# A change to a kernel

A Trainium2 kernel in raw Bass. Each change is traced through the code before it is run; then its result is given, and at the end why.

## The inputs

From the reference program:

~~~python
D_MODEL = 1024
BATCH = 1
SEQ = 2048
DEPTH = 1
D_MIX = D_MODEL
D_HYENA = D_MIX // 2
D_POOL = D_MIX - D_HYENA
HYENA_ORDER = 2
SHORT_CONV = 3
FILTER_EMB = 33
FILTER_HIDDEN = 64
FILTER_INNER = 2
DECAY_TARGET = 1e-2
FAST_DECAY_PCT = 0.3
SLOW_DECAY_PCT = 1.5
POOL_WINDOWS = (2, 4, 8, 16)
N_POOL_GROUPS = len(POOL_WINDOWS)
POOL_GROUP = D_POOL // N_POOL_GROUPS
D_HY_STREAMS = (HYENA_ORDER + 1) * D_HYENA
D_IN_PROJ = D_HY_STREAMS + D_HYENA + 2 * D_POOL
DEEPNORM_ALPHA = (2.0 * DEPTH) ** 0.25
DEEPNORM_BETA = (8.0 * DEPTH) ** -0.25
LN_EPS = 1e-5
kernel_name = "hybrid_hyena_pool_adaln_deepnorm_encoder"
_drawn_inputs = setup_inputs
def setup_inputs(seed: int = 0) -> dict:
    key = jax.random.key(seed)
    ks = jax.random.split(key, 21)
    f32 = jnp.float32
    def nrm(k, shape, scale):
        return jax.random.normal(k, shape, f32) * scale
    n = DEPTH
    return {
        "x": nrm(ks[0], (BATCH, SEQ, D_MODEL), 1.0),
        "c": nrm(ks[1], (BATCH, D_MODEL), 1.0),
        "w_ada": nrm(ks[2], (n, D_MODEL, 3 * D_MODEL), 0.5 * D_MODEL ** -0.5),
        "b_ada": nrm(ks[3], (n, 3 * D_MODEL), 0.02),
        "w_in": nrm(ks[4], (n, D_MODEL, D_IN_PROJ), D_MODEL ** -0.5),
        "b_in": nrm(ks[5], (n, D_IN_PROJ), 0.02),
        "conv_w": nrm(ks[6], (n, SHORT_CONV, D_HY_STREAMS), SHORT_CONV ** -0.5),
        "conv_b": nrm(ks[7], (n, D_HY_STREAMS), 0.02),
        "filt_w1": nrm(ks[8], (n, FILTER_EMB, FILTER_HIDDEN), FILTER_EMB ** -0.5),
        "filt_b1": nrm(ks[9], (n, FILTER_HIDDEN), 0.1),
        "filt_w_inner": nrm(ks[10], (n, FILTER_INNER, FILTER_HIDDEN, FILTER_HIDDEN), FILTER_HIDDEN ** -0.5),
        "filt_b_inner": nrm(ks[11], (n, FILTER_INNER, FILTER_HIDDEN), 0.1),
        "filt_w_out": nrm(ks[12], (n, FILTER_HIDDEN, HYENA_ORDER * 2 * D_HYENA),
                          FILTER_HIDDEN ** -0.5 * (SEQ / 8.0) ** -0.5),
        "filt_freq": 1.0 + nrm(ks[13], (n, FILTER_HIDDEN), 0.1),
        "hyena_bias": nrm(ks[14], (n, HYENA_ORDER, D_HYENA), 1.0),
        "pool_w": nrm(ks[15], (n, N_POOL_GROUPS, POOL_GROUP, POOL_GROUP), POOL_GROUP ** -0.5),
        "pool_scale": 1.0 + nrm(ks[16], (n, D_POOL), 0.1),
        "w_out": nrm(ks[17], (n, D_MIX, D_MODEL), D_MIX ** -0.5 * DEEPNORM_BETA),
        "b_out": nrm(ks[18], (n, D_MODEL), 0.02),
        "ln_g": 1.0 + nrm(ks[19], (n, D_MODEL), 0.05),
        "ln_b": nrm(ks[20], (n, D_MODEL), 0.02),
    }
def setup_inputs(seed=0):
    import zlib
    import numpy as np
    out = dict(_drawn_inputs(seed))
    spreads = {}
    factors = {'b_in': 3.832, 'pool_scale': 8.0, 'b_out': 8.0, 'ln_b': 2.95}
    for name, (base, spread) in spreads.items():
        noise = np.random.default_rng([zlib.crc32(name.encode()), seed]).standard_normal(out[name].shape)
        drawn = base * np.exp(spread * noise) if base else spread * noise
        out[name] = jnp.asarray(drawn.astype(out[name].dtype))
    for name, factor in factors.items():
        out[name] = (out[name] * factor).astype(out[name].dtype)
    return out
~~~

## The kernel

This version passes the check below. Parts that the changes do not touch are left out, as marked.

~~~python
from contextlib import ExitStack
import math
import numpy as np
import concourse.bass as bass
from concourse import mybir
F32 = mybir.dt.float32
F32R = mybir.dt.float32r
ALU = mybir.AluOpType
ACT = mybir.ActivationFunctionType
P = 128
D = 1024
L = 2048
DH = 512
NF = 2 * L
KT = D // P
PROJ = 3 * DH + DH + 2 * DH
EMB, HID = 33, 64
GS = L // P
GF = NF // P
NU = 16
CH = 512
# ... lines 22 to 25 left out
PAD = 8
# ... lines 27 to 30 left out
def _hilo(a, axis):
    hi = _round12(a)
    lo = _round12(np.asarray(a, np.float64) - hi)
    return np.ascontiguousarray(np.stack([hi, lo], axis=axis))
def shape_tables():
# ... lines 36 to 47 left out
    w1s = _hilo(parts[0], 2)
    w1f = _hilo(np.stack(parts, 2), 3)
# ... lines 50 to 53 left out
    iw1 = _hilo(back, 3)
# ... lines 55 to 57 left out
    gen = np.block([[c, -s], [s, c]])
# ... lines 59 to 61 left out
    first = np.zeros((P, P))
    first[0:64, 0:32], first[0:64, 64:96] = np.cos(a0), -np.sin(a0)
    first[0:64, 64] = 1.0 - 2.0 * (n % 2)
    first[64:128, 32:64], first[64:128, 96:128] = np.cos(a32), -np.sin(a32)
    first_inv = first.T.copy()
    first_inv[0] *= 0.5
    first_inv[64] *= 0.5
    at_row = np.array([64 * i + 32 * (t2 // 16 % 2) + 16 * (t2 // 32) + t2 % 16 for i in range(2) for t2 in range(64)])
    side_by_side = np.array([2 * r + i for i in range(2) for r in range(64)])
    def of_filter(a):
        out = np.zeros_like(a)
# ... lines 73 to 88 stand in the diff
    bands = (EMB - 1) // 2
    w = f32(2.0 * math.pi / L) * np.arange(L, dtype=f32)[:, None]
    f = np.linspace(1e-4, bands - 1, bands, dtype=f32)[None, :]
    fw = (f * w).astype(np.float64)
    z = np.concatenate([t, np.cos(fw), -np.sin(fw)], axis=-1).astype(f32)
# ... lines 94 to 97 left out
    z2 = np.concatenate([grouped(z).reshape(L, EMB).T, grouped(z[::-1]).reshape(L, EMB).T], 0)
    dec = np.stack([grouped(dec), grouped(dec[::-1])], 2)
    edge = np.ones((4, 2, PAD))
    for gi, win in enumerate(WINDOWS):
        h = win // 2
        for i in range(h):
            edge[gi, 0, i] = win / (i + h)
        for i in range(h - 1):
            edge[gi, 1, PAD - 1 - i] = win / (1 + i + h)
# ... lines 107 to 114 stand in the diff
def laid_out(given):
    return {"t_xt": np.ascontiguousarray(given["x"][0].T),
            "t_win": np.ascontiguousarray(given["w_in"][0].reshape(KT, P, PROJ // P, P).transpose(2, 1, 0, 3))}
def mm3(nc, out, w, m, start, stop):
    nc.tensor.matmul(out, w[0], m[0], start=start, stop=False, skip_group_check=True)
    nc.tensor.matmul(out, w[0], m[1], start=False, stop=False, skip_group_check=True)
    return nc.tensor.matmul(out, w[1], m[0], start=False, stop=stop, skip_group_check=True)
def f32(ap):
    return ap.bitcast(F32)
def plain(eng, sem, value):
    eng.wait_ge(sem, value)
def after(eng, sem, count):
    if not (isinstance(count, int) and count <= 0):
        eng.wait_ge(sem, count)
U = 4
# ... lines 130 to 132 left out
def pipeline(eng, units, steps, peel=(0,)):
    bodies = units // U
    steps = [step if len(step) == 3 else (*step, 2) for step in steps]
    first = max(1, *(-(-(lag + start) // U) for _, lag, start in steps))
# ... lines 137 to 153 left out
class Scope:
# ... lines 155 to 163 left out
    def sb(self, name, shape, dt=F32):
        return self.ctx.enter_context(self.nc.sbuf_tensor(f"{self.tag}_{name}", shape, dt))
    def ps(self, name, shape):
        return self.ctx.enter_context(self.nc.psum_tensor(f"{self.tag}_{name}", shape, F32))
    def sem(self, name):
        self.semaphores.append(self.nc.alloc_semaphore(f"{self.tag}_{name}"))
        return self.semaphores[-1]
    def sems(self, name, n=2):
        return [self.sem(f"{name}{i}") for i in range(n)]
    def block(self):
        return self.ctx.enter_context(self.nc.Block())
def front(nc, t, hfil, wfil, tabs, scale1, shift, rows):
# ... lines 176 to 180 left out
    with Scope(nc, "net") as s:
# ... lines 182 to 200 left out
        zeroed, loaded, step, split_hi, split_lo, copied = (
            s.sem(n) for n in ("zeroed", "loaded", "step", "split_hi", "split_lo", "copied"))
        lin_done, arg_done, turn_done, fold_done, sin_done = (
            s.sems(n) for n in ("lin_done", "arg_done", "turn_done", "fold_done", "sin_done"))
        w_in, g_in = s.sems("w_in", KT), s.sems("g_in")
        wraw_in, whi_done, wlo_done = (s.sem(n) for n in ("wraw_in", "whi_done", "wlo_done"))
        c_loaded, b_loaded, silu_done, acc_done, sum_done, cols_done, gate_done, prod_done, rows_out = (
            s.sem(n) for n in ("c_loaded", "b_loaded", "silu_done", "acc_done", "sum_done", "cols_done",
# ... lines 209 to 212 left out
        def _(sp):
            sp.dma_start(feat[0:2 * EMB, :], t["t_z"][:, :]).then_inc(loaded, 16)
            with nc.allow_non_contiguous_dma(reason="columns of small vectors"):
                for half in range(2):
                    hs = slice(64 * half, 64 * half + 64)
                    for c, src in ((0, t["filt_b1"]), (3, t["filt_freq"])):
                        sp.dma_start(cols[hs, c:c + 1], src.rearrange("o p -> p o")).then_inc(loaded, 16)
                    sp.dma_start(cols[hs, 1:3], t["filt_b_inner"][0, :, :].rearrange("i p -> p i")).then_inc(loaded, 16)
            sp.wait_ge(zeroed, 1)
            for half in range(2):
                hs = slice(64 * half, 64 * half + 64)
# ... lines 224 to 230 left out
            wsrc = t["w_ada"][0, :, :].rearrange("(k p) n -> p k n", p=P)
            for q in range(2):
                cols_q = slice(2 * D + q * CH, 2 * D + (q + 1) * CH)
                sp.dma_start(wa[:, :, cols_q], wsrc[:, :, cols_q]).then_inc(g_in[q], 16)
            with nc.allow_non_contiguous_dma(reason="columns of small vectors"):
# ... lines 236 to 248 stand in the diff
            pool.wait_ge(zeroed, 1)
            nc.gpsimd.memset(ones[:, :], 1.0).then_inc(zeroed, 1)
            pool.wait_ge(whi_done, 1)
            nc.gpsimd.tensor_tensor(wfil[:, 1, :, :], wraw[:, :, :], f32(wfil[:, 0, :, :]),
                                    ALU.subtract).then_inc(wlo_done, 1)
            pool.wait_ge(wlo_done, 1)
        @block.tensor
        def _(pe):
            def layer_product(layer):
                src, k = (feat, 2 * EMB) if layer == 0 else (h[:, :, :].rearrange("p a b -> p (a b)"), P)
                for a in range(2):
                    if layer:
                        pe.wait_ge(sin_done[a], layer)
                    for c in range(2 * a, 2 * a + 2):
                        mm = nc.tensor.matmul(ps[:, c, :], wl[0:k, layer, :], src[0:k, c * CH:(c + 1) * CH],
                                              start=True, stop=True)
                    mm.then_inc(lin_done[a], 1)
            def gate_product(q):
                pe.wait_ge(g_in[q], 16)
                for k in range(KT):
                    mm = nc.tensor.matmul(ps_gate[0:1, q, :], c_silu[:, k:k + 1],
                                          wa[:, k, 2 * D + q * CH:2 * D + (q + 1) * CH], start=k == 0, stop=k == KT - 1)
                mm.then_inc(sum_done, 1)
# ... lines 272 to 280 left out
            for j in range(16):
                mm = nc.tensor.matmul(ps_cols[:, j:j + 1], acc[:, j * P:(j + 1) * P], ones[:, :], start=True, stop=True,
                                      skip_group_check=True)
            mm.then_inc(sum_done, 1)
        @block.vector
        def _(dve):
            def weigh(k):
                dve.wait_ge(w_in[k], 16)
                if k == 0:
                    dve.wait_ge(silu_done, 1)
                    nc.vector.tensor_scalar(acc[:, :], wa[:, 0, 0:2 * D], c_silu[:, 0:1], None,
                                            ALU.mult).then_inc(acc_done, 1)
                else:
                    dve.wait_ge(acc_done, k)
                    nc.vector.scalar_tensor_tensor(out=acc[:, :], in0=wa[:, k, 0:2 * D], scalar=c_silu[:, k:k + 1],
                                                   in1=acc[:, :], op0=ALU.mult, op1=ALU.add).then_inc(acc_done, 1)
            n = 0
            for layer in range(3):
                for a in range(2):
# ... lines 300 to 302 left out
                    nc.vector.tensor_scalar(arg[:, a, :], psf[:, a, :], cols[:, layer:layer + 1], cols[:, 3:4],
                                            ALU.add, ALU.mult).then_inc(arg_done[a], 1)
                weigh(3 * layer)
                for a in range(2):
                    dve.wait_ge(turn_done[a], 2 * layer + 2)
                    for c in (C1, C2):
                        nc.vector.scalar_tensor_tensor(out=arg[:, a, :], in0=turn[:, a, :], scalar=-c,
                                                       in1=arg[:, a, :], op0=ALU.mult, op1=ALU.add).then_inc(step, 1)
# ... lines 311 to 356 left out
        for step, lag in steps:
# ... lines 358 to 363 left out
def filter_stage1(nc, t, tabs, hfil, wfil, kseq):
    with Scope(nc, "fs1") as s:
        e0 = s.sb("e0", [1, P])
        bias = s.sb("bias", [1, 2, DH])
        tab = [s.sb(f"tab{b}", [P, 2, 2, P], F32R) for b in range(3)]
        dec = [s.sb(f"dec{b}", [P, 2, DH]) for b in range(3)]
        kf = [s.sb(f"k{b}", [P, 2, DH]) for b in range(3)]
# ... lines 371 to 379 left out
        stored = s.sems("stored", 4)
        block = s.block()
        N = 2 * GS
        @block.sync
        def _(sp):
# ... lines 385 to 394 left out
            def store(n):
                sp.wait_ge(evac_done[n % 2], n // 2 + 1)
                sp.dma_start(group_rows(kseq[n % 2], n // 2), xo[n % 4][:, :, :]).then_inc(stored[n % 4], 16)
# ... lines 398 to 408 left out
        def _(pe):
            def gen(n):
# ... lines 411 to 413 left out
                for part, (a, b) in enumerate(((0, 0), (0, 1), (1, 0))):
                    for h in range(2):
                        hs = slice(64 * h, 64 * h + 64)
                        mm = nc.tensor.matmul(gen_ps[r][:, h, :], hfil[hs, a, g, :], wfil[hs, b, o, :],
                                              start=part == 0, stop=part == 2 and (g > 0 or h == 1), skip_group_check=True)
                if g == 0:
                    mm = nc.tensor.matmul(gen_ps[r][:, 0, :], e0[:, :], bias[0:1, o, :], start=False, stop=True,
                                          skip_group_check=True)
                mm.then_inc(gen_done[r], 1)
            def stage1(n):
# ... lines 424 to 427 left out
                for h in range(2):
                    for part, (a, m) in enumerate(((0, khi), (0, klo), (1, khi))):
                        for jj in range(2):
                            js = slice(64 * jj, 64 * jj + 64)
                            mm = nc.tensor.matmul(s1_ps[r][:, jj, :], tab[g % 3][js, h, a, :], m[r3][js, h, :],
                                                  start=h == 0 and part == 0, stop=h == 1 and part == 2,
                                                  skip_group_check=True)
# ... lines 435 to 463 left out
            def evac(n):
                act.wait_ge(s1_done[n % 2], n // 2 + 1)
                after(act, stored[n % 4], 16 * (n // 4))
                nc.scalar.activation(xo[n % 4][:, :, :], s1_ps[n % 2][:, :, :], ACT.Copy).then_inc(evac_done[n % 2], 1)
# ... lines 468 to 511 left out
        n, c, b, bank = q // 4, q % 4, q // 4 % 2, q % 2
# ... lines 513 to 535 left out
    def conv(self, dve, n, step, count, done, parts=1):
# ... lines 537 to 539 left out
        rows = [[self.row[:, PAD - 1 + i:PAD - 1 + i + L].rearrange("p (a j g) -> p j a g", j=parts, g=L // 32 // parts)[:, j]
                 for j in range(parts)] for i in range(3)]
# ... lines 542 to 556 left out
        self.nc, self.pj, self.first, self.base = nc, pj, first, base
# ... lines 558 to 571 left out
        j, use = part % 2, 2 * i + part // 2
# ... lines 573 to 576 left out
        src = self.pj.cv[:, 0:L].rearrange("p (q g) -> p g q", g=GS)
# ... lines 578 to 580 left out
    def read(self, act, i, part):
        j, use = part % 2, 2 * i + part // 2
        act.wait_ge(self.tr_done[j], use + 1)
        after(act, self.st_stored[j], 16 * use)
        self.nc.scalar.activation(self.st[j][:, :, :], self.px[j][:, :], ACT.Copy).then_inc(self.tr_read[j], 1)
    def store(self, sp, vx, i, part):
        j, use = part % 2, 2 * i + part // 2
        sp.wait_ge(self.tr_read[j], use + 1)
        col = P * (self.base + i)
        sp.dma_start(vx[:, 4 * part:4 * part + 4, col:col + P], self.st[j][:, :, :]).then_inc(self.st_stored[j], 16)
# ... lines 591 to 595 left out
        self.nc, self.pj, self.first, self.base = nc, pj, first, base
# ... lines 597 to 607 left out
        q, b, use = 4 * (self.first + 2 * i + 1) + c, c % 2, 2 * i + c // 2
# ... lines 609 to 620 left out
    def store(self, sp, g2, i, c):
        b, use = c % 2, 2 * i + c // 2
        sp.wait_ge(self.g2_done[b], use + 1)
        cols = slice(c * CH, (c + 1) * CH)
        sp.dma_start(g2[self.base + i, :, cols], self.pj.cv[:, cols]).then_inc(self.g2_stored, 16)
# ... lines 626 to 630 left out
def values_and_filters(nc, t, tabs, pj, scale1, shift, kseq, kfreq, vx):
    with Scope(nc, "p1") as s:
        tn = Turned(nc, s, pj, 0, 0)
        xt = [s.sb(f"xt{b}", [P, 2, CH]) for b in range(2)]
        xt += [pj.cv[:, 2 * b * CH:2 * (b + 1) * CH].rearrange("p (a c) -> p a c", a=2) for b in range(2)]
        gen = s.sb("gen", [P, 2, P], F32R)
        first = s.sb("first", [P, 2, P], F32R)
        a = [s.sb(f"a{b}", [P, 2, DH]) for b in range(3)]
        ahi = [s.sb(f"ahi{b}", [P, 2, DH], F32R) for b in range(2)]
        alo = [s.sb(f"alo{b}", [P, 2, DH], F32R) for b in range(2)]
        out = [s.sb(f"out{b}", [P, 2, DH]) for b in range(3)]
        ps = [s.ps(f"ps{b}", [P, 2, CH]) for b in range(2)]
        tabs_in, copied = s.sem("tabs_in"), s.sem("copied")
        xt_in, u_done, uhi_done, ulo_done = (s.sems(n, 4) for n in ("xt_in", "u_done", "uhi_done", "ulo_done"))
        a_in, stored = s.sems("a_in", 3), s.sems("stored", 3)
# ... lines 646 to 648 left out
        N = 2 * NU
# ... lines 650 to 652 left out
        turn_at = {step + 1 + part: (i, part) for step, i in conv_at.items() for part in range(4)}
        S = N + 7
# ... lines 655 to 666 left out
            def store(n):
                sp.wait_ge(even_out[n % 2], n // 2 + 1)
                sp.wait_ge(odd_out[n % 2], n // 2 + 1)
                sp.dma_start(pair_rows(kfreq[n // NU], n % NU), out[n % 3][:, :, :]).then_inc(stored[n % 3], 16)
# ... lines 671 to 745 left out
        def _(act):
# ... lines 747 to 755 left out
            def evac(n):
                act.wait_ge(mm_done[n % 2], n // 2 + 1)
                after(act, stored[n % 3], 16 * (n // 3))
                nc.scalar.activation(out[n % 3][:, 0, :], ps[n % 2][:, 0, :], ACT.Copy).then_inc(even_out[n % 2], 1)
# ... lines 760 to 776 left out
        def _(dve):
# ... lines 778 to 797 left out
            def evac(n):
                dve.wait_ge(mm_done[n % 2], n // 2 + 1)
                after(dve, stored[n % 3], 16 * (n // 3))
                nc.vector.tensor_copy(out[n % 3][:, 1, :], ps[n % 2][:, 1, :]).then_inc(odd_out[n % 2], 1)
# ... lines 802 to 816 left out
def signal_stage1(nc, tabs, pj, vx, xseq, g2):
    with Scope(nc, "p2") as s:
# ... lines 819 to 822 left out
        tab = [s.sb(f"tab{b}", [P, 2, P], F32R) for b in range(3)]
        xo = [s.sb(f"xo{b}", [P, 2, DH]) for b in range(3)]
        ps = [s.ps(f"ps{b}", [P, 2, CH]) for b in range(2)]
        z_in, tab_in, stored = (s.sems(n, 3) for n in ("z_in", "tab_in", "stored"))
        hi_done, lo_done, mm_done, out0, out1 = (s.sems(n) for n in ("hi_done", "lo_done", "mm_done", "out0", "out1"))
        block = s.block()
        first = 16
        S = GS + 6
        chunk_at = {2 * c + 1: c for c in range(8)}
        @block.sync
        def _(sp):
# ... lines 834 to 839 left out
            def store(n):
                sp.wait_ge(out0[n % 2], n // 2 + 1)
                sp.wait_ge(out1[n % 2], n // 2 + 1)
                sp.dma_start(group_rows(xseq, n), xo[n % 3][:, :, :]).then_inc(stored[n % 3], 16)
# ... lines 844 to 856 left out
            for b in range(3):
                sp.wait_ge(stored[b], 16 * len(range(b, GS, 3)))
# ... lines 859 to 866 left out
        def _(pe):
            def unit(n):
# ... lines 869 to 873 left out
                for part, (w, m) in enumerate(((0, zhi), (0, zlo), (1, zhi))):
                    for jj in range(2):
                        js = slice(64 * jj, 64 * jj + 64)
                        mm = nc.tensor.matmul(ps[r][:, jj, :], tab[n % 3][js, w, :], m[r][js, :],
                                              start=part == 0, stop=part == 2, skip_group_check=True)
                mm.then_inc(mm_done[r], 1)
# ... lines 880 to 886 left out
        def _(act):
            def high(n):
                act.wait_ge(z_in[n % 3], 16 * (n // 3) + 16)
                after(act, mm_done[n % 2], n // 2)
                nc.scalar.activation(zhi[n % 2][:, :], z[n % 3][:, :], ACT.Copy).then_inc(hi_done[n % 2], 1)
            def evac(n):
                act.wait_ge(mm_done[n % 2], n // 2 + 1)
                after(act, stored[n % 3], 16 * (n // 3))
                nc.scalar.activation(xo[n % 3][:, 0, :], ps[n % 2][:, 0, :], ACT.Copy).then_inc(out0[n % 2], 1)
# ... lines 896 to 907 left out
        def _(dve):
            def low(n):
                dve.wait_ge(hi_done[n % 2], n // 2 + 1)
                after(dve, mm_done[n % 2], n // 2)
                nc.vector.tensor_tensor(zlo[n % 2][:, :], z[n % 3][:, :], f32(zhi[n % 2][:, :]),
                                        ALU.subtract).then_inc(lo_done[n % 2], 1)
            def evac(n):
                dve.wait_ge(mm_done[n % 2], n // 2 + 1)
                after(dve, stored[n % 3], 16 * (n // 3))
                nc.vector.tensor_copy(xo[n % 3][:, 1, :], ps[n % 2][:, 1, :]).then_inc(out1[n % 2], 1)
            for step in range(S):
                if step < GS:
                    low(step)
                if 0 <= step - 2 < GS:
                    evac(step - 2)
                c = due(chunk_at, step - 2)
                if c is not None and c == 3:
                    gt.conv(dve, 0)
                if c is not None and c >= 4:
                    gt.gate(dve, 0, c - 4)
def spectrum_product(nc, tag, tabs, t, pj, xseq, kfreq, bseq, first, vx=None, g2=None):
# ... lines 929 to 952 stand in the diff
        conv_at = {4 * i + 5: i for i in range(4)}
        turn_at = {4 * i + 6 + part // 2: i for i in range(4) for part in (0, 2)}
        @block.sync
        def _(sp):
            def load_a(n):
# ... lines 958 to 989 stand in the diff
                    if step - 2 in turn_at:
                        i = turn_at[step - 2]
                        for part in range(4):
                            if 4 * i + 6 + part // 2 == step - 2:
                                tn.store(sp, vx, i, part)
                if gt and 0 <= step - 3 < 16 and (step - 3) % 8 >= 4:
                    gt.store(sp, g2, (step - 3) // 8, (step - 3) % 4)
            sp.wait_ge(stored, 16 * NU)
            if tn:
                tn.finish(sp, 4)
            if gt:
                gt.finish(sp, 2)
        @block.gpsimd
# ... lines 1003 to 1041 stand in the diff
                    fwd(step)
                if step < 16:
                    pj.half_chunk(pe, q0 + step, 0)
                if 0 <= step - 1 < NU:
                    inv(step - 1)
                if step < 16:
                    pj.half_chunk(pe, q0 + step, 1)
                if tn and step in turn_at:
                    i = turn_at[step]
                    for part in range(4):
                        if 4 * i + 6 + part // 2 == step:
                            tn.turn(pe, i, part)
# ... lines 1054 to 1082 stand in the diff
                        tn.to_row(act, c // 4, c % 4)
                    elif c % 8 < 4:
# ... lines 1085 to 1117 stand in the diff
                if gt and 0 <= c < 16:
                    if c % 8 == 3:
# ... lines 1120 to 1129 stand in the diff
        x = [s.sb(f"x{b}", [P, 2, DH]) for b in range(2)]
        xhi = s.sb("xhi", [P, 2, DH], F32R)
        xlo = s.sb("xlo", [P, 2, DH], F32R)
        x1 = [s.sb(f"x1{b}", [P, DH]) for b in range(2)]
        z = [s.sb(f"z{b}", [P, DH]) for b in range(2)]
# ... lines 1135 to 1141 left out
        xhi_done, xlo_done = s.sem("xhi_done"), s.sem("xlo_done")
        x_in, x1_in, itab_in, ftab_in, inv_done, z_done, zhi_done, zlo_done, fwd_done, out0, out1, stored = (
            s.sems(n) for n in ("x_in", "x1_in", "itab_in", "ftab_in", "inv_done", "z_done", "zhi_done", "zlo_done",
                                "fwd_done", "out0", "out1", "stored"))
        block = s.block()
        q0 = 40
        S = GS + 7
        chunk_at = {2 * c + 1: c for c in range(8)}
        @block.sync
        def _(sp):
            def load_inv(n):
                if n < GS:
# ... lines 1154 to 1157 left out
                    sp.dma_start(f32(itab[r][:, :, :, :]), tabs["iw1"][n, :, :, :, :]).then_inc(itab_in[r], 16)
                    after(sp, z_done[r], n // 2)
                    sp.dma_start(x1[r][:, :], vx[:, n, DH:2 * DH]).then_inc(x1_in[r], 16)
            def load_fwd(n):
                if n < GS:
                    r = n % 2
                    after(sp, fwd_done[r], n // 2)
                    sp.dma_start(f32(ftab[r][:, :, :]), tabs["w1s"][n, :, :, :]).then_inc(ftab_in[r], 16)
            def store(n):
                r, used = n % 2, n // 2
                sp.wait_ge(out0[r], used + 1)
                sp.wait_ge(out1[r], used + 1)
                sp.dma_start(group_rows(xseq, n), xo[r][:, :, :]).then_inc(stored[r], 16)
# ... lines 1171 to 1187 left out
            for b in range(2):
                sp.wait_ge(stored[b], 16 * GS // 2)
            gt.finish(sp, 1)
        @block.gpsimd
        def _(pool):
            def zlow(n):
# ... lines 1194 to 1196 left out
                nc.gpsimd.tensor_tensor(zlo[r][:, :], z[r][:, :], f32(zhi[r][:, :]),
                                        ALU.subtract).then_inc(zlo_done[r], 1)
# ... lines 1199 to 1205 left out
        def _(pe):
            def inv(n):
# ... lines 1208 to 1211 left out
                for m in range(2):
                    mm = mm3(nc, z_ps[r][:, :], (itab[r][:, m, 0, :], itab[r][:, m, 1, :]),
                             (xhi[:, m, :], xlo[:, m, :]), m == 0, m == 1)
                mm.then_inc(inv_done[r], 1)
            def fwd(n):
# ... lines 1217 to 1221 left out
                for part, (w, m) in enumerate(((0, zhi), (0, zlo), (1, zhi))):
                    for jj in range(2):
                        js = slice(64 * jj, 64 * jj + 64)
                        mm = nc.tensor.matmul(s_ps[r][:, jj, :], ftab[r][js, w, :], m[r][js, :],
# ... lines 1226 to 1238 left out
        def _(act):
# ... lines 1240 to 1249 left out
            def evac(n):
                r, used = n % 2, n // 2
                act.wait_ge(fwd_done[r], used + 1)
                after(act, stored[r], 16 * used)
                nc.scalar.activation(xo[r][:, 0, :], s_ps[r][:, 0, :], ACT.Copy).then_inc(out0[r], 1)
# ... lines 1255 to 1268 left out
        def _(dve):
# ... lines 1270 to 1280 left out
            def evac(n):
                r, used = n % 2, n // 2
                dve.wait_ge(fwd_done[r], used + 1)
                after(dve, stored[r], 16 * used)
                nc.vector.tensor_copy(xo[r][:, 1, :], s_ps[r][:, 1, :]).then_inc(out1[r], 1)
# ... lines 1286 to 1422 left out
def last_inverse(nc, t, tabs, bseq, rows, g2, ya, gate_bias, whl):
    with Scope(nc, "fin") as s:
# ... lines 1425 to 1427 left out
        tab = [s.sb(f"tab{b}", [P, 2, 2, P], F32R) for b in range(4)]
# ... lines 1429 to 1437 left out
        hi_done, lo_done, mm_done, y_done, w_in, w_scaled, whi_done, wlo_done = (
            s.sems(n) for n in ("hi_done", "lo_done", "mm_done", "y_done", "w_in", "w_scaled", "whi_done", "wlo_done"))
# ... lines 1440 to 1485 left out
        def _(act):
# ... lines 1487 to 1493 left out
            def evac(n):
                r = n % 2
                act.wait_ge(mm_done[r], n // 2 + 1)
                after(act, tr_done[r], n // 2)
                nc.scalar.activation(z[r][:, :], z_ps[r][:, :], ACT.Copy).then_inc(z_done[r], 1)
# ... lines 1499 to 1534 left out
def output_norm(nc, t, ya, yp, whl, gate_bias, out):
    with Scope(nc, "out") as s:
        yb = s.sb("yb", [P, 4, L])
        yhi = [s.sb(f"yhi{b}", [P, KT, P], F32R) for b in range(2)]
        ylo = [s.sb(f"ylo{b}", [P, KT, P], F32R) for b in range(2)]
# ... lines 1540 to 1551 left out
        x_in, hi_done, lo_done, mm_done, step, skip_done, sum_done, var_done, root_done, norm_done, scaled, o_done, stored = (
# ... lines 1553 to 1556 left out
        def _(sp):
# ... lines 1558 to 1560 left out
            def load(it, b):
# ... lines 1562 to 1564 left out
                src = t["x"][0, row:row + P, :] if isinstance(it, int) else t["x"][0, bass.ds(row, P), :]
# ... lines 1566 to 1571 left out
            def store(it, b):
                r, used = at(it, b, 2)
                sp.wait_ge(o_done[r], used + 1)
                row = P * (U * it + b)
                dst = out[0, row:row + P, :] if isinstance(it, int) else out[0, bass.ds(row, P), :]
                sp.dma_start(dst, o[r][:, :]).then_inc(stored[r], 16)
# ... lines 1578 to 1582 left out
        def _(pe):
            def unit(it, b):
                r, used = at(it, b, 2)
                after(pe, sum_done[r], used)
                for part in range(2):
                    pe.wait_ge(lo_done[r], 2 * used + part + 1)
                    for h in range(2):
                        cols = slice(h * CH, (h + 1) * CH)
                        for k in range(4 * part, 4 * part + 4):
                            mm = mm3(nc, ps[r][:, h, :], (yhi[r][:, k, :], ylo[r][:, k, :]),
# ... lines 1593 to 1614 left out
        def _(pool):
# ... lines 1616 to 1618 left out
            for n in range(GS):
# ... lines 1620 to 1622 left out
                nc.gpsimd.tensor_tensor(o[b][:, :], res[b][:, :], ln_g[:, :], ALU.mult).then_inc(scaled[b], 1)
                pool.wait_ge(scaled[b], it + 1)
                nc.gpsimd.tensor_tensor(o[b][:, :], o[b][:, :], ln_b[:, :], ALU.add).then_inc(o_done[b], 1)
        @block.vector
        def _(dve):
            def low(it, b):
# ... lines 1629 to 1632 left out
                nc.vector.tensor_tensor(ylo[r][:, 0:4, :], ya[:, :, cols],
                                        f32(yhi[r][:, 0:4, :]), ALU.subtract).then_inc(lo_done[r], 1)
                dve.wait_ge(hi_done[r], 2 * used + 2)
                nc.vector.tensor_tensor(ylo[r][:, 4:8, :], yb[:, :, cols],
                                        f32(yhi[r][:, 4:8, :]), ALU.subtract).then_inc(lo_done[r], 1)
            def skip(it, b):
# ... lines 1639 to 1641 left out
                nc.vector.scalar_tensor_tensor(out=res[r][:, :], in0=x[r][:, :], scalar=ALPHA, in1=gate_bias[:, :],
                                               op0=ALU.mult, op1=ALU.add).then_inc(skip_done[r], 1)
            def norm(it, b):
# ... lines 1645 to 1654 left out
                nc.vector.tensor_tensor(res[r][:, :], ps[r][:, :, :].rearrange("p a b -> p (a b)"), res[r][:, :],
                                        ALU.add).then_inc(sum_done[r], 1)
# ... lines 1657 to 1665 left out
                then(nc.vector.tensor_tensor(sm[r][:, 2:3], sm[r][:, 2:3], sm[r][:, 1:2], ALU.mult))
                then(nc.vector.tensor_scalar(sm[r][:, 2:3], sm[r][:, 2:3], -0.5, 1.5, ALU.mult, ALU.add))
                then(nc.vector.tensor_tensor(sm[r][:, 3:4], sm[r][:, 2:3], sm[r][:, 1:2], ALU.mult))
                assert done[0] == STEPS
                nc.vector.tensor_scalar(res[r][:, :], res[r][:, :], mv[r][:, 0:1], sm[r][:, 3:4],
                                        ALU.subtract, ALU.mult).then_inc(norm_done[r], 1)
            pipeline(dve, GS, [(low, 0), (skip, 0), (norm, 1)])
def encoder_layer(nc, t, out):
# ... lines 1674 to 1676 left out
    kfreq = scratch("kfreq", [2, NF, DH])
    xseq = [scratch(f"xseq{o}", [NF, DH]) for o in range(2)]
    bseq = [scratch(f"bseq{o}", [NF, DH]) for o in range(2)]
    vx = scratch("vx", [P, GS, 2 * DH])
    g2 = scratch("g2", [4, P, L])
# ... lines 1682 to 1688 stand in the diff
        with (nc.sbuf_tensor("hfil", [P, 2, GS, P], F32R, side="right") as hfil,
              nc.sbuf_tensor("wfil", [P, 2, 2, DH], F32R, side="right") as wfil):
            front(nc, t, hfil, wfil, tabs, scale1, shift, rows)
            filter_stage1(nc, t, tabs, hfil, wfil, kseq)
        with Scope(nc, "prj") as u:
            pj = Projection(nc, t, u)
            values_and_filters(nc, t, tabs, pj, scale1, shift, kseq, kfreq, vx)
            signal_stage1(nc, tabs, pj, vx, xseq[0], g2)
            spectrum_product(nc, "p3", tabs, t, pj, xseq[0], kfreq[0], bseq[0], 6, vx=vx)
            between_orders(nc, tabs, pj, vx, bseq[0], xseq[1], g2)
            spectrum_product(nc, "p5", tabs, t, pj, xseq[1], kfreq[1], bseq[1], 12, g2=g2)
            pooling(nc, t, pj, yp)
        with (nc.sbuf_tensor("ya", [P, 4, L], F32, side="right") as ya,
              nc.sbuf_tensor("gate_bias", [P, D], F32, side="right") as gate_bias,
              nc.sbuf_tensor("whl", [P, 2, KT, D], F32R, side="right") as whl):
            last_inverse(nc, t, tabs, bseq[1], rows, g2, ya, gate_bias, whl)
# ... lines 1705 to 1723 left out
~~~

## The check

Each version is built for the chip and then run in the instruction-level simulator with its race detector on. The run must end, and the outputs must be finite and agree with the reference within bounds. A version can fail by a data race, a semaphore race, a deadlock, NaN or inf, wrong values, a read of memory that it has not written, or a refusal by the build. The simulator fills memory that was never written with NaN and refuses most reads of bytes that still belong to an earlier tile.

## Change 1, to the kernel above

~~~diff
--- before.py
+++ after.py
@@ -73,16 +73,14 @@
         out[np.ix_(at_row, side_by_side)] = a
         return out
     def forward(mats):
-        out = np.zeros((P, 4, P))
+        out = np.zeros((P, 2, P))
         for i in range(2):
-            for o in range(2):
-                out[at_row, 2 * i + o, 64 * i:64 * i + 64] = mats[i][:, 64 * o:64 * o + 64]
+            out[at_row, i, :] = mats[i]
         return out
     def backward(mats):
         out = np.zeros((P, 2, P))
         for i in range(2):
-            for o in range(2):
-                out[64 * o:64 * o + 64, i, at_row] = mats[o][64 * i:64 * i + 64, :]
+            out[:, i, at_row] = mats[i]
         return out
     f32 = np.float32
     t = np.linspace(0.0, 1.0, L, dtype=f32)[:, None]
@@ -107,8 +105,7 @@
     return {
         "t_w1f": w1f, "t_w1s": w1s, "t_iw1": iw1,
         "t_kgen": _hilo(of_filter(gen), 1), "t_kfirst": _hilo(of_filter(first), 1),
-        "t_f0": _hilo(forward((first, gen)), 2), "t_f1": _hilo(forward((gen, gen)), 2),
-        "t_i0": _hilo(backward((first_inv, gen.T)), 2), "t_i1": _hilo(backward((gen.T, gen.T)), 2),
+        "t_fwd": _hilo(forward((first, gen)), 2), "t_inv": _hilo(backward((first_inv, gen.T)), 2),
         "t_z": np.ascontiguousarray(z2), "t_decay": np.ascontiguousarray(dec),
         "t_edge": np.ascontiguousarray(edge, f32), "t_eye": np.eye(P, dtype=f32),
     }
@@ -236,13 +233,13 @@
                 sp.dma_start(b_cols[:, :], t["b_ada"][0, 0:2 * D].rearrange("(k p) -> p k", p=P)).then_inc(b_loaded, 16)
             sp.dma_start(b_gate[:, :], t["b_ada"][:, 2 * D:3 * D]).then_inc(b_loaded, 16)
             sp.dma_start(b_out[:, :], t["b_out"]).then_inc(b_loaded, 16)
-            for name in ("w1f", "kgen", "kfirst", "f0", "f1", "i0", "i1"):
+            for name in ("w1f", "kgen", "kfirst", "fwd", "inv"):
                 sp.dma_start(tabs[name], t["t_" + name]).then_inc(copied, 16)
             sp.wait_ge(prod_done, 1)
             sp.wait_ge(gate_done, 1)
             sp.dma_start(rows, gate[:, :, :]).then_inc(rows_out, 16)
             sp.wait_ge(rows_out, 16)
-            sp.wait_ge(copied, 7 * 16)
+            sp.wait_ge(copied, 5 * 16)
         @block.gpsimd
         def _(pool):
             nc.gpsimd.memset(wl[:, :, :], 0.0).then_inc(zeroed, 1)
@@ -929,24 +926,25 @@
     with Scope(nc, tag) as s:
         tn = Turned(nc, s, pj, first, 4) if vx is not None else None
         gt = Gated(nc, s, pj, first, 2) if g2 is not None else None
-        fwd_tab = s.sb("fwd", [P, 4, 2, P], F32R)
-        inv_tab = [s.sb(f"inv{b}", [P, 2, 2, P], F32R) for b in range(2)]
+        fwd_tab = s.sb("fwd", [P, 2, 2, P], F32R)
+        inv_tab = s.sb("inv", [P, 2, 2, P], F32R)
         a = [s.sb(f"a{b}", [P, 2, DH]) for b in range(2)]
         ahi = s.sb("ahi", [P, 2, DH], F32R)
         alo = s.sb("alo", [P, 2, DH], F32R)
-        kf = [s.sb(f"kf{b}", [P, 2, DH]) for b in range(2)]
+        k_re = [s.sb(f"k_re{b}", [P, 2, DH]) for b in range(2)]
+        k_im = s.sb("k_im", [P, 2, DH])
         y = s.sb("y", [P, 2, DH])
-        by_im = s.sb("by_im", [P, 2, DH])
+        us = s.sb("us", [P, 2, DH])
         yhi = s.sb("yhi", [P, 2, DH], F32R)
         ylo = s.sb("ylo", [P, 2, DH], F32R)
         out = s.sb("out", [P, 2, DH])
         u_ps = s.ps("u", [P, 2, CH])
         b_ps = s.ps("b", [P, 2, CH])
-        f_in, i_in, real_bins = s.sem("f_in"), s.sem("i_in"), s.sem("real_bins")
-        a_in, k_in = s.sems("a_in"), s.sems("k_in")
-        ahi_done, alo_done, u_done, mul_done, y_done, yhi_done, ylo_done, b_done, out_done, stored = (
-            s.sem(n) for n in ("ahi_done", "alo_done", "u_done", "mul_done", "y_done", "yhi_done",
-                               "ylo_done", "b_done", "out_done", "stored"))
+        f_in, i_in, kim_in, real_bins = s.sem("f_in"), s.sem("i_in"), s.sem("kim_in"), s.sem("real_bins")
+        a_in, kre_in = s.sems("a_in"), s.sems("kre_in")
+        ahi_done, alo_done, u_done, swap_done, straight_done, turn_done, y_done, yhi_done, ylo_done, b_done, out_done, stored = (
+            s.sem(n) for n in ("ahi_done", "alo_done", "u_done", "swap_done", "straight_done", "turn_done", "y_done",
+                               "yhi_done", "ylo_done", "b_done", "out_done", "stored"))
         block = s.block()
         q0 = 4 * first
         S = NU + 8
@@ -958,32 +956,38 @@
                 if n < NU:
                     after(sp, alo_done, n - 1)
                     sp.dma_start(a[n % 2][:, :, :], pair_rows(xseq, n)).then_inc(a_in[n % 2], 16)
-            def load_k(n):
+            def k_rows(n, o):
+                return kfreq[256 * n:256 * n + 256, :].rearrange("(i r o) c -> o r i c", i=2, o=2)[o]
+            def load_k_re(n):
                 if n < NU:
-                    after(sp, mul_done, 2 * n - 2)
-                    src = kfreq[256 * n:256 * n + 256, :].rearrange("(p i) c -> p i c", i=2)
-                    sp.dma_start(kf[n % 2][:, :, :], src).then_inc(k_in[n % 2], 16)
+                    after(sp, straight_done, 2 * n - 2)
+                    for h in range(2):
+                        sp.dma_start(k_re[n % 2][64 * h:64 * h + 64, :, :], k_rows(n, 0)).then_inc(kre_in[n % 2], 16)
+            def load_k_im(n):
+                if n < NU:
+                    after(sp, turn_done, n)
+                    for h in range(2):
+                        sp.dma_start(k_im[64 * h:64 * h + 64, :, :], k_rows(n, 1)).then_inc(kim_in, 16)
             def store(n):
                 sp.wait_ge(out_done, n + 1)
                 sp.dma_start(pair_rows(bseq, n), out[:, :, :]).then_inc(stored, 16)
-            sp.dma_start(f32(fwd_tab[:, :, :, :]), tabs["f0"][:, :, :, :]).then_inc(f_in, 16)
+            sp.dma_start(f32(fwd_tab[:, :, :, :]), tabs["fwd"][:, :, :, :]).then_inc(f_in, 16)
             load_a(0)
-            load_k(0)
-            for b in range(2):
-                sp.dma_start(f32(inv_tab[b][:, :, :, :]), tabs[f"i{b}"][:, :, :, :]).then_inc(i_in, 16)
+            load_k_re(0)
+            load_k_im(0)
             load_a(1)
-            load_k(1)
+            sp.dma_start(f32(inv_tab[:, :, :, :]), tabs["inv"][:, :, :, :]).then_inc(i_in, 16)
+            load_k_re(1)
             if tn:
                 sp.dma_start(tn.eye[:, :], t["t_eye"][:, :]).then_inc(tn.eye_in, 16)
-            sp.wait_ge(u_done, 1)
-            sp.dma_start(f32(fwd_tab[:, :, :, :]), tabs["f1"][:, :, :, :]).then_inc(f_in, 16)
-            for step in range(S):
+            for step in range(S):
+                if step < NU:
+                    load_k_re(step + 2)
+                    load_k_im(step + 1)
+                if 0 <= step - 1 < NU:
+                    store(step - 1)
                 if step < NU:
                     load_a(step + 2)
-                if 0 <= step - 2 < NU:
-                    store(step - 2)
-                if step < NU:
-                    load_k(step + 2)
                     if step % 4 == 2:
                         pj.load_w(sp, first + step // 4 + 2)
                 if tn:
@@ -1003,39 +1007,30 @@
         def _(pool):
             for n in range(S):
                 if n < NU:
-                    pool.wait_ge(mul_done, 2 * n + 2)
-                    if n == 0:
-                        pool.wait_ge(real_bins, 2)
-                    nc.gpsimd.tensor_tensor(y[:, 0, :], y[:, 0, :], by_im[:, 1, :], ALU.subtract).then_inc(y_done, 1)
-                    nc.gpsimd.tensor_tensor(y[:, 1, :], y[:, 1, :], by_im[:, 0, :], ALU.add).then_inc(y_done, 1)
                     if n % 4 == 1:
                         pj.split_w(pool, first + n // 4 + 1)
         @block.tensor
         def _(pe):
             def fwd(n):
                 pe.wait_ge(alo_done, n + 1)
-                after(pe, mul_done, 2 * n)
-                if n < 2:
-                    pe.wait_ge(f_in, 16 * n + 16)
-                for o in range(2):
-                    for i in range(2):
-                        k = 2 * i + o
-                        mm = mm3(nc, u_ps[:, o, :], (fwd_tab[:, k, 0, :], fwd_tab[:, k, 1, :]),
-                                 (ahi[:, i, :], alo[:, i, :]), i == 0, i == 1)
+                after(pe, swap_done, 2 * n)
+                after(pe, straight_done, 2 * n)
+                if n == 0:
+                    pe.wait_ge(f_in, 16)
+                for i in range(2):
+                    k = 0 if n == 0 and i == 0 else 1
+                    mm = mm3(nc, u_ps[:, i, :], (fwd_tab[:, k, 0, :], fwd_tab[:, k, 1, :]),
+                             (ahi[:, i, :], alo[:, i, :]), True, True)
                 mm.then_inc(u_done, 1)
             def inv(n):
                 pe.wait_ge(ylo_done, n + 1)
                 after(pe, out_done, n)
                 if n == 0:
-                    pe.wait_ge(i_in, 32)
-                tab = inv_tab[1 if n else 0]
+                    pe.wait_ge(i_in, 16)
                 for i in range(2):
-                    for part, (w, m) in enumerate(((0, yhi), (0, ylo), (1, yhi))):
-                        for o in range(2):
-                            rows = slice(64 * o, 64 * o + 64)
-                            mm = nc.tensor.matmul(b_ps[:, o, :], tab[rows, i, w, :], m[rows, i, :],
-                                                  start=i == 0 and part == 0, stop=i == 1 and part == 2,
-                                                  skip_group_check=True)
+                    k = 0 if n == 0 and i == 0 else 1
+                    mm = mm3(nc, b_ps[:, i, :], (inv_tab[:, k, 0, :], inv_tab[:, k, 1, :]),
+                             (yhi[:, i, :], ylo[:, i, :]), True, True)
                 mm.then_inc(b_done, 1)
             for step in range(S):
                 if step < NU:
@@ -1054,29 +1049,31 @@
         @block.scalar
         def _(act):
             def ahigh(n):
-                act.wait_ge(a_in[n % 2], 16 * (n // 2) + 16)
-                after(act, u_done, n)
-                nc.scalar.activation(ahi[:, :, :], a[n % 2][:, :, :], ACT.Copy).then_inc(ahi_done, 1)
+                if n < NU:
+                    act.wait_ge(a_in[n % 2], 16 * (n // 2) + 16)
+                    after(act, u_done, n)
+                    nc.scalar.activation(ahi[:, :, :], a[n % 2][:, :, :], ACT.Copy).then_inc(ahi_done, 1)
+            def swap(n):
+                act.wait_ge(u_done, n + 1)
+                after(act, y_done, n)
+                for i in (1, 0):
+                    if i == 0:
+                        act.wait_ge(straight_done, 2 * n + 1)
+                    nc.scalar.activation(us[0:64, i, :], u_ps[64:128, i, :], ACT.Copy, scale=-1.0)
+                    nc.scalar.activation(us[64:128, i, :], u_ps[0:64, i, :], ACT.Copy).then_inc(swap_done, 1)
             def yhigh(n):
-                act.wait_ge(y_done, 2 * n + 2)
+                act.wait_ge(y_done, n + 1)
                 after(act, b_done, n)
                 nc.scalar.activation(yhi[:, :, :], y[:, :, :], ACT.Copy).then_inc(yhi_done, 1)
             def evac(n):
                 act.wait_ge(b_done, n + 1)
                 after(act, stored, 16 * n)
                 nc.scalar.activation(out[:, :, :], b_ps[:, :, :], ACT.Copy).then_inc(out_done, 1)
+            ahigh(0)
             for step in range(S):
                 if step < NU:
-                    ahigh(step)
-                if 0 <= step - 2 < NU:
-                    evac(step - 2)
-                if 0 <= step - 1 < NU:
-                    yhigh(step - 1)
-                if tn and step - 1 in turn_at:
-                    i = turn_at[step - 1]
-                    for part in range(4):
-                        if 4 * i + 6 + part // 2 == step - 1:
-                            tn.read(act, i, part)
+                    swap(step)
+                    ahigh(step + 1)
                 c = step - 1
                 if 0 <= c < 16:
                     if tn:
@@ -1085,33 +1082,57 @@
                         gt.to_row(act, c // 8, c % 4)
                     else:
                         gt.silu(act, c // 8, c % 4)
+                if 0 <= step - 1 < NU:
+                    evac(step - 1)
+                if tn and step - 1 in turn_at:
+                    i = turn_at[step - 1]
+                    for part in range(4):
+                        if 4 * i + 6 + part // 2 == step - 1:
+                            tn.read(act, i, part)
+                if step < NU:
+                    yhigh(step)
         @block.vector
         def _(dve):
             def alow(n):
-                dve.wait_ge(ahi_done, n + 1)
-                after(dve, u_done, n)
-                nc.vector.tensor_tensor(alo[:, :, :], a[n % 2][:, :, :], f32(ahi[:, :, :]), ALU.subtract).then_inc(alo_done, 1)
+                if n < NU:
+                    dve.wait_ge(ahi_done, n + 1)
+                    after(dve, u_done, n)
+                    nc.vector.tensor_tensor(alo[:, :, :], a[n % 2][:, :, :], f32(ahi[:, :, :]),
+                                            ALU.subtract).then_inc(alo_done, 1)
             def ylow(n):
                 dve.wait_ge(yhi_done, n + 1)
                 after(dve, b_done, n)
                 nc.vector.tensor_tensor(ylo[:, :, :], y[:, :, :], f32(yhi[:, :, :]), ALU.subtract).then_inc(ylo_done, 1)
-            def multiply(n):
+            def straight(n):
                 dve.wait_ge(u_done, n + 1)
-                dve.wait_ge(k_in[n % 2], 16 * (n // 2) + 16)
+                dve.wait_ge(kre_in[n % 2], 32 * (n // 2) + 32)
                 after(dve, ylo_done, n)
-                nc.vector.tensor_tensor(y[:, :, :], u_ps[:, :, :], kf[n % 2][:, 0:1, :].broadcast_to([P, 2, DH]),
-                                        ALU.mult).then_inc(mul_done, 1)
-                after(dve, y_done, 2 * n)
-                nc.vector.tensor_tensor(by_im[:, :, :], u_ps[:, :, :], kf[n % 2][:, 1:2, :].broadcast_to([P, 2, DH]),
-                                        ALU.mult).then_inc(mul_done, 1)
                 if n == 0:
-                    dve.wait_ge(mul_done, 2)
-                    nc.vector.tensor_copy(y[0:1, 1, :], by_im[0:1, 1, :]).then_inc(real_bins, 1)
+                    dve.wait_ge(kim_in, 32)
+                    nc.vector.tensor_copy(k_re[0][64:65, 0, :], k_im[64:65, 0, :]).then_inc(real_bins, 1)
                     dve.wait_ge(real_bins, 1)
-                    nc.vector.memset(by_im[0:1, :, :], 0.0).then_inc(real_bins, 1)
+                    nc.vector.memset(k_im[0:1, 0, :], 0.0).then_inc(real_bins, 1)
+                    nc.vector.memset(k_im[64:65, 0, :], 0.0).then_inc(real_bins, 1)
+                    dve.wait_ge(real_bins, 3)
+                for i in range(2):
+                    if i == 1:
+                        dve.wait_ge(swap_done, 2 * n + 1)
+                    nc.vector.tensor_tensor(y[:, i, :], u_ps[:, i, :], k_re[n % 2][:, i, :], ALU.mult).then_inc(straight_done, 1)
+            def turned(n):
+                dve.wait_ge(swap_done, 2 * n + 2)
+                dve.wait_ge(kim_in, 32 * n + 32)
+                nc.vector.tensor_tensor(us[:, :, :], us[:, :, :], k_im[:, :, :], ALU.mult).then_inc(turn_done, 1)
+            def add(n):
+                dve.wait_ge(straight_done, 2 * n + 2)
+                dve.wait_ge(turn_done, n + 1)
+                nc.vector.tensor_tensor(y[:, :, :], y[:, :, :], us[:, :, :], ALU.add).then_inc(y_done, 1)
+            alow(0)
             for step in range(S):
                 if step < NU:
-                    alow(step)
+                    straight(step)
+                    turned(step)
+                    add(step)
+                    alow(step + 1)
                 c = step - 2
                 if tn and step in conv_at:
                     tn.conv(dve, conv_at[step])
@@ -1120,10 +1141,8 @@
                         gt.conv(dve, c // 8)
                     elif c % 8 >= 4:
                         gt.gate(dve, c // 8, c % 4)
-                if 0 <= step - 1 < NU:
-                    ylow(step - 1)
                 if step < NU:
-                    multiply(step)
+                    ylow(step)
 def between_orders(nc, tabs, pj, vx, bseq, xseq, g2):
     with Scope(nc, "p4") as s:
         gt = Gated(nc, s, pj, 10, 1)
@@ -1682,7 +1701,7 @@
     yp = scratch("yp", [4, P, L])
     rows = scratch("rows", [2, D])
     tabs = {n: scratch("own_" + n, list(t["t_" + n].shape))
-            for n in ("w1f", "w1s", "iw1", "kgen", "kfirst", "f0", "f1", "i0", "i1")}
+            for n in ("w1f", "w1s", "iw1", "kgen", "kfirst", "fwd", "inv")}
     with Scope(nc, "all") as s:
         scale1 = s.sb("scale1", [P, KT])
         shift = s.sb("shift", [P, KT])
~~~

### Trace

1. The diff, hunk by hunk.
- `forward`/`backward`: `forward`'s table shrinks to `[P, 2, P]`, the shape `backward`'s already had; slot 0 holds the first-block matrix, slot 1 the general one.
- Table names: `t_fwd`, `t_inv` replace four tables; `front` copies five, `copied` awaited at `5 * 16`; `tabs` scratch follows.
- Allocations: `fwd_tab`, `inv_tab` at `[P, 2, 2, P]`; `k_re[2]`, `k_im`, `us` replace `kf`, `by_im`; new semaphores `kim_in`, `kre_in`, `swap_done`, `straight_done`, `turn_done`.
- Sync: `k_rows`, `load_k_re`, `load_k_im` (two 64-partition DMAs each); `store` lag 1; the `f1` reload goes.
- Pool: the `y` additions and their waits go.
- Tensor: `fwd`, `inv` write bank `i` from block `i` alone.
- Scalar: `swap` reads `u_ps`, writes `us`; new order.
- Vector: `straight`, `turned`, `add` replace `multiply`; new order.

2. Tables. Five names, 16 each, give 80 = `5 * 16`. `_hilo(..., 2)` on `[128, 2, 128]` gives `[128, 2, 2, 128]`, equal to both SBUF tables. `f_in` and `i_in` get one DMA each, awaited at 16. SBUF: tables fall from 4096 + 2·2048 to 2·2048 bytes; `k_im` adds 4096; net zero.

3. Does the layout still match? Old `fwd`: partition `64*i + r` of bank `o` held column `64*o + r` of `mats[i]`. New: partition `64*o + r` of bank `i` holds the same value, with `k = 0` only for `n == 0 and i == 0`, as `f0` = (first, gen), `f1` = (gen, gen) did. Old `kf` row `2p + o` with `p = 64i + r` is row `128i + 2r + o`; `"(i r o)"` with `i=2, o=2` gives r = 64 and that same row. Partitions 0:64 get `re*k_re - im*k_im` (the `scale=-1.0` copy), 64:128 get `im*k_re + re*k_im`. `backward` gives `out[64o + r, i, at_row] = mats[i][64o + r]`; the old code used `mats[o][64i + r]` with its `i` as component and `o` as block, the same matrix. For n = 0, partition 64 block 0 takes the old imaginary slot as real factor, and both `k_im` entries are zeroed, as before. The arithmetic agrees.

4. Can ScalarE and VectorE meet in one bank of `u_ps`? The Trainium skill, "PSUM — Partial Sum Buffer", states that two engines reading one bank and quadrant at once collide. Each `u_ps[:, i, :]` is 512 fp32, one bank. Trip n: VectorE reads bank 0, `straight_done` becomes 2n+1; ScalarE reads bank 1, `swap_done` becomes 2n+1. ScalarE takes bank 0 after `act.wait_ge(straight_done, 2 * n + 1)`; VectorE takes bank 1 after `dve.wait_ge(swap_done, 2 * n + 1)`. The first copy of each pair has no increment; the same page calls the ScalarE and VectorE queues strict FIFO, so the second copy's increment stands for both, as the two-increment `mul_done` relied on before. `fwd(n)` overwrites after both counts reach 2n: for n = 15, 30 each.

5. `us` and `y`. `swap(n)` waits `y_done >= n`, set by `add(n-1)`, the last reader of `us`. `turned` waits `swap_done >= 2n+2`; `add` waits `straight_done >= 2n+2` and `turn_done >= n+1`, which cover the same-engine reads. `straight(n)` rewrites `y` after `ylo_done >= n`; `ylow(n-1)` itself waited `yhi_done >= n`, so ScalarE's read is over too. `y_done` now rises once per trip, and `yhigh` waits n+1.

6. `k_re` slots. `load_k_re(2)` waits `straight_done >= 2`, both reads of slot 0 in trip 0; `load_k_re(15)` waits 28, the end of trip 13. `kre_in[0]` is awaited at 32, 64, …, 256; `kre_in[1]` likewise. Can a later load fill the count? Load n+2 is issued only after `straight(n)` has passed its wait, so each value needs both halves complete.

7. `k_im`, single buffer. `load_k_im(n)` waits `turn_done >= n`, the read in `turned(n-1)`; `turned(n)` waits `32n + 32`: 32, 288 for n = 8, 512 for n = 15. Only one pair is ever in flight.

8. The n = 0 patch. The copy waits `kre_in[0] >= 32` and `kim_in >= 32`; the memsets follow `real_bins >= 1`; all three increments come from one queue and `real_bins >= 3` precedes the products. `load_k_im(1)` waits `turn_done >= 1`, later than the memsets. Start partitions are 0 and 64.

9. Operands. Every VectorE two-input SBUF instruction starts both inputs at partition 0; `straight` has one PSUM input. The ScalarE copies move 64 partitions from start 64 to start 0 and back, one input each. The Trainium skill does not say that an activation may or may not shift partitions; its NCC_IBIR297 rule in "VectorE: DVE Perf Modes" concerns two-input VectorE instructions. This remains an open build risk. `mm3(..., True, True)` opens each bank with `start=True`; both operands are F32R over 128 partitions.

10. Deadlock, trip 0. Sync loads, `ahigh(0)`, `alow(0)`, `fwd(0)`; `u_done` = 1. `swap` bank 1 and `straight` bank 0 need nothing of each other, then cross. `turned`, `add`, then `alow(1)` waits `ahi_done >= 2`, given by `ahigh(1)` right after `swap(0)`; `a[1]` was loaded in the prologue. `ylow(0)` waits `yhigh(0)`, the last item of ScalarE step 0, needing only `y_done >= 1`.

11. A middle trip s. `evac(s-1)` needs `inv(s-1)` on tensor step s, which needs `ylow(s-1)` from vector step s-1, and `stored >= 16(s-1)` from `store(s-2)` at sync step s-1. Sync step s: `load_k_im(s+1)` waits `turned(s)`, which needs `swap(s)` and the load from step s-1; `store(s-1)` follows `evac(s-1)`; `load_a(s+2)` waits `alo_done >= s+1`, long met, and feeds `ahigh(s+2)` at scalar step s+1. `fwd(s+1)` needs `alow(s+1)`, issued before `ylow(s)`. No cycle. Last: `store(15)` at step 16 < S = 24, `stored` reaches 256.

12. The side work. `to_row(c = s-1)` needs tensor step s-1. It now precedes `evac` and `yhigh(s)`, so vector step s ends only after it. `tn.conv(i)` at vector step 4i+5 precedes `ylow`; `to_row` of chunk 4(i+1) comes at scalar step 4i+5 and can wait on that conv, which needs `alow(4i+6)`, fed by the earlier `ahigh`. `tn.read` at step s needs `turn` at tensor step s-1 and stores from sync steps lagging two, unchanged in lag. `gt.silu` of c = 4 at scalar step 5 meets `gt.conv` at vector step 5, before `ylow(5)`; `gt.gate` uses c = s-2, an earlier scalar step. The bodies of `conv`, `silu`, `to_row`, `load_w` and `split_w` are left out. The pool lost `mul_done` and `real_bins` waits, which paced `split_w`; its own waits are among the omitted lines.

13. Weighing. Counts, layouts and orders close on printed lines. The riskiest new access is the shared reading of `u_ps` by two engines, closed by `act.wait_ge(straight_done, 2 * n + 1)` and `dve.wait_ge(swap_done, 2 * n + 1)`. Remaining risks are the partition-shifted copy at build, then the unpaced `split_w`. The forecast is a pass.

Verdict before the run: it passes the check (chance of passing: 70 in 100).

### Result

The version passed the check. It also gave the right result on a Trainium2 chip.

## Why change 1 passed

A near version failed with a data race:

~~~text
PsumBankConflict: PSUM bank conflict (core 0): DVE READ(p3_u) and the earlier Activation READ(p3_u) both use PSUM bank 4, partitions 0-31, and nothing orders them: the earlier instruction is Activation instruction #242 and engine DVE is only synchronized with Activation instructions through #240.
Prior Instruction I-5154 : ACT Activation out=[dt.float32@p3_us_set+65536:[[1024, 64], [1, 1024]]] in=[dt.float32@p3_u_set:[[1024, 64], [1, 1024]], 0, 1, 0] func=ActivationFunctionType.Copy  update:S[p3_swap_done]++1
[cut]
~~~

From that version to this one (the hunks that bear on the fault; 2 others are left out):

~~~diff
--- before.py
+++ after.py
@@ -1015,5 +1015,5 @@
                 pe.wait_ge(alo_done, n + 1)
                 after(pe, swap_done, 2 * n)
-                after(pe, straight_done, n)
+                after(pe, straight_done, 2 * n)
                 if n == 0:
                     pe.wait_ge(f_in, 16)
@@ -1057,6 +1057,9 @@
                 act.wait_ge(u_done, n + 1)
                 after(act, y_done, n)
-                nc.scalar.activation(us[0:64, :, :], u_ps[64:128, :, :], ACT.Copy, scale=-1.0).then_inc(swap_done, 1)
-                nc.scalar.activation(us[64:128, :, :], u_ps[0:64, :, :], ACT.Copy).then_inc(swap_done, 1)
+                for i in (1, 0):
+                    if i == 0:
+                        act.wait_ge(straight_done, 2 * n + 1)
+                    nc.scalar.activation(us[0:64, i, :], u_ps[64:128, i, :], ACT.Copy, scale=-1.0)
+                    nc.scalar.activation(us[64:128, i, :], u_ps[0:64, i, :], ACT.Copy).then_inc(swap_done, 1)
             def yhigh(n):
                 act.wait_ge(y_done, n + 1)
@@ -1112,5 +1115,8 @@
                     nc.vector.memset(k_im[64:65, 0, :], 0.0).then_inc(real_bins, 1)
                     dve.wait_ge(real_bins, 3)
-                nc.vector.tensor_tensor(y[:, :, :], u_ps[:, :, :], k_re[n % 2][:, :, :], ALU.mult).then_inc(straight_done, 1)
+                for i in range(2):
+                    if i == 1:
+                        dve.wait_ge(swap_done, 2 * n + 1)
+                    nc.vector.tensor_tensor(y[:, i, :], u_ps[:, i, :], k_re[n % 2][:, i, :], ALU.mult).then_inc(straight_done, 1)
             def turned(n):
                 dve.wait_ge(swap_done, 2 * n + 2)
~~~

The change makes two engines read the same PSUM tensor on every trip: ScalarE in `swap` and VectorE in `straight` both read `u_ps`. The Trainium skill, "PSUM — Partial Sum Buffer", states that two engines on one bank and quadrant at once collide, reads against reads included, and that colliding readers mostly get wrong data. Each `u_ps[:, i, :]` is 512 fp32 values, one bank.

In the near version both engines started on `u_done >= n + 1` and read `u_ps[..., :, :]` across both banks, with no wait on each other's read of that trip. The message names this pair: the DVE read and the earlier Activation read of `p3_u`, the copy with `update:S[p3_swap_done]++1`, in bank 4, partitions 0-31.

The passing version splits the reads by bank and crosses them. VectorE takes `i = 0` first and ScalarE takes `i = 1` first. ScalarE enters bank 0 only after `act.wait_ge(straight_done, 2 * n + 1)`, and VectorE enters bank 1 only after `dve.wait_ge(swap_done, 2 * n + 1)`. Neither first read waits on the other engine's read of that trip, so no cycle forms. `straight_done` now rises twice per trip, so `fwd` waits for `2 * n` before overwriting `u_ps`. The near version on a chip: not run; the skill page gives status 1004 for such an overlap.

The trace in hindsight. Step 4 decided it: it set the two crossing waits against the bank rule, the pair the near version's message names. One aside there is false: "as the two-increment `mul_done` relied on before". Both old products carried `.then_inc(mul_done, 1)`, so no increment stood for an unsignalled instruction; the strict FIFO statement and the pass carry that point. The other counts hold on recount. The result settles the doubt of step 9: the partition-shifted ScalarE copy was built and gave right values on the chip. Step 12 rested on left-out bodies (`conv`, `silu`, `to_row`, `load_w`, `split_w`); the run showed no race or deadlock from the unpaced `split_w`.

To carry over. When a change adds a second engine reading a PSUM tensor, check for each bank that a semaphore orders the two reads, since a shared wait on the matmul's completion does not. After splitting an instruction per bank, recount every wait on its semaphore.
